# A change to a kernel

A Trainium2 kernel in raw Bass. Each change is traced through the code before it is run; then its result is given, and at the end why.

## The inputs

From the reference program:

~~~python
D_MODEL = 1024
BATCH = 1
SEQ = 1024
DEPTH = 1
HEAD_DIM = 64
DSA_HEADS = 8
IDX_HEADS = 8
IDX_DIM = 64
TOPK_MAX = 256
SWA_HEADS = 8
SWA_KV_HEADS = 2
WINDOW = 128
BLOCK = 128
MEM_TOKENS = 256
MEM_HEADS = 4
MEM_HEAD_DIM = D_MODEL // MEM_HEADS
D_MIX = (DSA_HEADS + SWA_HEADS) * HEAD_DIM
D_FF = 4 * D_MODEL
ROPE_THETA = 10000.0
LN_EPS = 1e-5
DEEPNORM_ALPHA = (2.0 * DEPTH) ** 0.25
DEEPNORM_BETA = (8.0 * DEPTH) ** -0.25
IN_SIZES = (DSA_HEADS * HEAD_DIM, HEAD_DIM, HEAD_DIM,
            IDX_HEADS * IDX_DIM, IDX_DIM, IDX_HEADS,
            SWA_HEADS * HEAD_DIM, SWA_KV_HEADS * HEAD_DIM, SWA_KV_HEADS * HEAD_DIM)
IN_COLS = sum(IN_SIZES)
kernel_name = "hymba_dsa_swa_sink_deepnorm_layer"
_drawn_inputs = setup_inputs
def setup_inputs(seed: int = 0) -> dict:
    key = jax.random.key(seed)
    ks = jax.random.split(key, 20)
    f32 = jnp.float32
    n = lambda k, shape, s: jax.random.normal(k, shape, f32) * s
    x = n(ks[0], (BATCH, SEQ, D_MODEL), 1.0)
    mem = n(ks[1], (BATCH, MEM_TOKENS, D_MODEL), 1.0)
    positions = jnp.broadcast_to(jnp.arange(SEQ, dtype=jnp.int32)[None, :], (BATCH, SEQ))
    return {
        "x": x,
        "mem": mem,
        "positions": positions,
        "w_in": n(ks[2], (DEPTH, D_MODEL, IN_COLS), D_MODEL ** -0.5),
        "b_in": n(ks[3], (DEPTH, IN_COLS), 0.01),
        "swa_sinks": n(ks[4], (DEPTH, SWA_HEADS), 0.5),
        "w_o": n(ks[5], (DEPTH, D_MIX, D_MODEL), D_MIX ** -0.5 * DEEPNORM_BETA),
        "ln1_g": 1.0 + n(ks[6], (DEPTH, D_MODEL), 0.02),
        "ln1_b": n(ks[7], (DEPTH, D_MODEL), 0.02),
        "wq_mem": n(ks[8], (DEPTH, D_MODEL, D_MODEL), D_MODEL ** -0.5),
        "wk_mem": n(ks[9], (DEPTH, D_MODEL, D_MODEL), D_MODEL ** -0.5),
        "wv_mem": n(ks[10], (DEPTH, D_MODEL, D_MODEL), D_MODEL ** -0.5),
        "wo_mem": n(ks[11], (DEPTH, D_MODEL, D_MODEL), D_MODEL ** -0.5 * DEEPNORM_BETA),
        "ln2_g": 1.0 + n(ks[12], (DEPTH, D_MODEL), 0.02),
        "ln2_b": n(ks[13], (DEPTH, D_MODEL), 0.02),
        "w_up": n(ks[14], (DEPTH, D_MODEL, D_FF), D_MODEL ** -0.5 * DEEPNORM_BETA),
        "w_down": n(ks[15], (DEPTH, D_FF, D_MODEL), D_FF ** -0.5 * DEEPNORM_BETA),
        "ln3_g": 1.0 + n(ks[16], (DEPTH, D_MODEL), 0.02),
        "ln3_b": n(ks[17], (DEPTH, D_MODEL), 0.02),
    }
def setup_inputs(seed=0):
    import zlib
    import numpy as np
    out = dict(_drawn_inputs(seed))
    spreads = {}
    factors = {'b_in': 8.0,
     'swa_sinks': 8.0,
     'ln1_g': 2.723,
     'ln1_b': 2.851,
     'ln2_g': 7.972,
     'ln2_b': 7.419,
     'ln3_g': 8.168,
     'ln3_b': 8.213}
    for name, (base, spread) in spreads.items():
        noise = np.random.default_rng([zlib.crc32(name.encode()), seed]).standard_normal(out[name].shape)
        drawn = base * np.exp(spread * noise) if base else spread * noise
        out[name] = __import__('jax').numpy.asarray(drawn.astype(out[name].dtype))
    for name, factor in factors.items():
        out[name] = (out[name] * factor).astype(out[name].dtype)
    return out
~~~

## The kernel

This version passes the check below. Parts that the changes do not touch are left out, as marked.

~~~python
import numpy as np
import concourse.bass as bass
from concourse import mybir
from concourse.alu_op_type import AluOpType as ALU
from contextlib import ExitStack
F32 = mybir.dt.float32
F32R = mybir.dt.float32r
I32 = mybir.dt.int32
U8 = mybir.dt.uint8
U16 = mybir.dt.uint16
BF16 = mybir.dt.bfloat16
ACT = mybir.ActivationFunctionType
AX = mybir.AxisListType
P = 128
SEQ = 1024
D = 1024
FF = 4096
HEAD = 64
HEADS = 8
MEM = 256
MEM_HEADS = 4
MEM_HEAD = D // MEM_HEADS
TOPK = 256
NT = SEQ // P
NK = D // P
HALF = 512
ALPHA = 2.0 ** 0.25
LN_EPS = 1e-5
SCALE = HEAD ** -0.5
MEM_SCALE = MEM_HEAD ** -0.5
IDX_SCALE = (HEAD ** -0.5) * (HEADS ** -0.5)
MASKED = -1.0e30
FIRST_TOPK_TILE = TOPK // P
V_COLS = HEADS + HEAD + 2 * HEAD
CHUNK = 2048
C_V, C_K, C_IQ, C_SQ, C_DQ = 0, 1, 2, 4, 6
C_MEM = 8
C_MIX = C_MEM + 4 * MEM_HEADS
C_G = C_MIX + 4
C_U = C_G + 4
C_MLP = C_U + 4
N_FF = FF // 256
N_CHUNKS = C_MLP + 2 * N_FF
TWO_PI = 2.0 * np.pi
PI_A = 6.28125
PI_B = float(np.float32(np.round((TWO_PI - PI_A) * 2 ** 20) / 2 ** 20))
PI_C = float(np.float32(TWO_PI - PI_A - PI_B))
ROUND = 1.5 * 2.0 ** 23
PI_DOWN = float(np.nextafter(np.float32(np.pi), np.float32(0)))
def rope_units():
    units = []
    for j, what in enumerate(("dkik", "sk")):
        units += [(C_K, j, (what, 0), hf) for hf in range(2)]
    for chunk, what in ((C_IQ, "iq"), (C_SQ, "sq"), (C_DQ, "dq")):
        for m in range(4):
            units += [(chunk + m // 2, m % 2, (what, m), hf) for hf in range(2)]
    return units
ROPE = rope_units()
N_ROPE_INDEX = 4 + 8
N_ROPE_FIRST = N_ROPE_INDEX + 4
N_ROPE_SWA = N_ROPE_INDEX + 8
BIAS_COLUMN = {("dkik", 0): 0, ("sk", 0): 1}
for _m in range(4):
    BIAS_COLUMN[("iq", _m)] = 2 + _m
    BIAS_COLUMN[("dq", _m)] = 6 + _m
    BIAS_COLUMN[("sq", _m)] = 10 + _m
HEAD_ROW = {"keys": 0, "iq": 2 * P, "D": 6 * P, "S": 10 * P}
IDX = [(i, h) for i in range(FIRST_TOPK_TILE, NT) for h in range(HEADS)]
ATT = [("S", i, h) for i in range(NT) for h in range(HEADS)]
ATT += [("D", i, h) for i in range(NT) for h in range(HEADS)]
def keys_of(unit):
    kind, i, _ = unit
    if kind == "D":
        return 0, i + 1
    return (i - 1, 2) if i else (0, 1)
A_ROPE = 0
A_MEM = A_ROPE + len(ROPE)
A_ATT = A_MEM + 10 * MEM_HEADS
A_UP = A_ATT + NT
L_ATT = 0
L_GEMM = L_ATT + len(ATT)
L_DOWN = L_GEMM + 3 * 2 * NT
T_ROT = 0
T_ATT = []
_n = T_ROT + len(ROPE)
for _u in ATT:
    T_ATT.append(_n)
    _n += (keys_of(_u)[1] + 3) // 4
T_O = _n
T_STAGE = T_O + 2 * NT
N_SEL = NT - FIRST_TOPK_TILE
WIDE = N_SEL - 2
TOP_BIT = 30
SIGN_BIT = -(1 << 31)
def wide_bit_counted(n):
    return TOP_BIT - n // 2 if n >= 0 and n % 2 == 0 and n // 2 <= TOP_BIT else None
MEM_UNIT = 4
def mem_step(n):
    first, count = 8, 10 * MEM_HEADS
    spread = NT * HEADS - first
    for use in range(count):
        if first + use * spread // count == n:
            return use
    return None
def last_uses():
    last = {}
    for r, (c, _, _, _) in enumerate(ROPE):
        last[c] = ("A", A_ROPE + r)
    for h in range(MEM_HEADS):
        for what, use in enumerate((0, 1, 5, 9)):
            last[C_MEM + 4 * h + what] = ("A", A_MEM + 10 * h + use)
    for n in range(12):
        stage, ch = divmod(n // 2, 2)
        last[C_MIX + n] = ("L", L_GEMM + 16 * stage + 8 * ch + NT - 1)
# ... lines 115 to 118 left out
LAST_USE = last_uses()
N_GEMM = 3 * 2 * NT
def transposed_at(g):
    stage, t = divmod(g - NT - 2, 2 * NT)
    return (stage, t) if 0 <= stage < 3 and 0 <= t < NT else None
def build_layer(nc, a):
    def place(name, shape, dtype, kb):
        return nc.alloc_sbuf_tensor_at(name, shape, dtype, offset=base + int(kb * 1024))
    base = (nc.sbuf_base + 63) // 64 * 64
    ctx = ExitStack()
    with ctx:
        def sem(name):
            return ctx.enter_context(nc.semaphore(name))
        def sems(name, n):
            return [sem(f"{name}{i}") for i in range(n)]
# ... lines 134 to 147 left out
        roped = [place(f"roped{s}", [P, HALF], F32, 156 + 2 * s) for s in range(2)]
        score, at = {}, 160.0
        for i in range(FIRST_TOPK_TILE, NT):
            score[i] = place(f"score{i}", [P, (i + 1) * P], F32, at)
            at += (i + 1) * P * 4 / 1024
        x_raw = [place(f"x_raw{k}", [P, SEQ], F32, (128 if k < 4 else 160) + 4 * (k % 4))
# ... lines 154 to 175 left out
        count = place("count", [P, N_SEL], F32, 204.0625)
        minus_rank = place("minus_rank", [P, N_SEL], F32, 204.09375)
        sign = place("sign", [P, N_SEL], F32, 204.125)
        trial = place("trial", [P, N_SEL], I32, 204.15625)
# ... lines 180 to 186 left out
        unread_wide = [place(f"unread_wide{s}", [P, SEQ], BF16, 97 + 4 * s) for s in range(2)]
        unread = [[place(f"unread{e}_{s}", [P, SEQ], U8, (197, 156)[e] + s) for s in range(2)] for e in range(2)]
# ... lines 189 to 219 left out
        banks = ctx.enter_context(nc.psum_tensor("banks", [P, 8 * HALF], F32))
        ring_a = [banks[:, s * HALF:(s + 1) * HALF] for s in range(2)]
        ring_l = [banks[:, (1 + s) * 2 * HALF:(2 + s) * 2 * HALF] for s in range(2)]
# ... lines 223 to 225 left out
        i_full, i_free = sems("i_full", 4), sems("i_free", 4)
# ... lines 227 to 229 left out
        def freed(eng, sem2, n):
            if n >= 2:
                eng.wait_ge(sem2[n % 2], n // 2)
        def filled(eng, sem2, n):
            eng.wait_ge(sem2[n % 2], n // 2 + 1)
        def emptied(eng, sem2, n):
            eng.wait_ge(sem2[n % 2], n // 2 + 1)
        def chunk_used(eng, c):
            if c == C_V:
                eng.wait_ge(v_full, NT)
                return
            ring, n = LAST_USE[c]
            filled(eng, a_full if ring == "A" else l_full, n)
        swa_out = [ring_l[s][:, HALF:] for s in range(2)]
        def indexed(eng, sem4, n):
            eng.wait_ge(sem4[n % 4], n // 4 + 1)
        def attended(eng, tile):
            if tile < NT:
                eng.wait_ge(swa_full, tile + 1)
            else:
                filled(eng, a_full, A_ATT + tile - NT)
        def normalised(eng, tile):
            if tile < NT:
                eng.wait_ge(swa_free, tile + 1)
            else:
                emptied(eng, a_free, A_ATT + tile - NT)
        def multiplied(eng, n):
            if n % HEADS == HEADS - 1:
                attended(eng, n // HEADS)
            else:
                eng.wait_ge(pv_done, n // HEADS * (HEADS - 1) + n % HEADS + 1)
# ... lines 261 to 288 left out
        trial_ready = sem("trial_ready")
        wide_counted = sem("wide_counted")
# ... lines 291 to 306 left out
        qk_dram = nc.dram_tensor("qk_dram", [2, 14 * P, SEQ], F32, kind="Internal").ap()
        g_dram = nc.dram_tensor("g_dram", [NK, P, D], F32, kind="Internal").ap()
        u_dram = nc.dram_tensor("u_dram", [NK, P, D], F32, kind="Internal").ap()
        CONSTS = [("ident", ident), ("rot", rot), ("swa_mask", swa_mask), ("causal", causal),
                  ("bias_qk", bias_qk)]
        N_CONSTS = len(CONSTS) + 2
        def slot_of(c):
            return c % 2 if c < C_MIX else (c - C_MIX) % 4
        def columns_of(c):
            return NK * V_COLS if c == C_V else CHUNK
# ... lines 317 to 334 left out
            def load_gb(n):
                sp.dma_start(gamma[:], a["gamma"][n].partition_broadcast(P)).then_inc(gb_in, 16)
                sp.dma_start(beta[:], a["beta"][n].partition_broadcast(P)).then_inc(gb_in, 16)
# ... lines 338 to 357 left out
            def mem_unit(c):
                use = 10 * ((c - C_MEM) // 4) + (0, 1, 5, 9)[(c - C_MEM) % 4]
                return next(n for n in range(NT * HEADS) if mem_step(n) == use)
            def load_keys():
                for s in range(2):
                    sp.wait_ge(qk_stored[s], 32 * 2)
                for j in range(4):
                    for part, key in enumerate((key_hi[j], key_lo[j])):
                        for half in range(2):
                            sp.dma_start(key[half * HEAD:(half + 1) * HEAD, :].bitcast(F32),
                                         qk_dram[part, j * HEAD:(j + 1) * HEAD, :]).then_inc(keys_in, 16)
# ... lines 369 to 433 left out
        def _(pe):
            def exact(dst, parts, first=True, final=True):
                for n, (lh, ll, rh, rl) in enumerate(parts):
                    pe.matmul(dst, lh, rh, start=(first and n == 0), stop=False)
                    pe.matmul(dst, lh, rl, start=False, stop=False)
                    last = pe.matmul(dst, ll, rh, start=False, stop=(final and n == len(parts) - 1))
                return last
            def parts_of(c, k):
                s, n = slot_of(c), columns_of(c)
                return [w[s][:, 0:n].rearrange("p (k n) -> p k n", k=k) for w in (w_hi, w_lo)]
# ... lines 444 to 467 left out
            def rotate(r):
                n = T_ROT + r
                if r == 0:
                    pe.wait_ge(v_done, NT)
                if r == N_ROPE_FIRST:
                    for n0 in range(len(IDX) - 3, len(IDX)):
                        indexed(pe, i_free, n0)
                pe.wait_ge(consts_in, 16 * N_CONSTS)
                emptied(pe, a_free, A_ROPE + r)
                freed(pe, t_free, n)
                pe.matmul(ring_t[n % 2][:], rot[:], q_raw[r % 2][:], start=True, stop=True)\
                    .then_inc(t_full[n % 2], 1)
            def project_and_rotate(r0, r1):
                for r in range(r0, r1 + 1):
                    if r < r1:
                        project(r)
                    if r > r0:
                        rotate(r - 1)
            def split_scores(dst, q, key, k0, width):
                for lo in range(0, width, HALF):
                    hi = min(lo + HALF, width)
                    pe.matmul(dst[:, lo:hi], q, key_hi[key][:, k0 + lo:k0 + hi], start=True, stop=False)
                    mm = pe.matmul(dst[:, lo:hi], q, key_lo[key][:, k0 + lo:k0 + hi], start=False, stop=True)
                return mm
            def index_scores(n):
                i, h = IDX[n]
                j = n // HEADS
                pe.wait_ge(keys_in, 16 * 16)
                pe.wait_ge(q_in[j % 3], 32 * (j // 3 + 1))
                if n == 0:
                    emptied(pe, a_free, A_ROPE + N_ROPE_FIRST - 2)
                    emptied(pe, a_free, A_ROPE + N_ROPE_FIRST - 1)
                elif n == 3:
                    emptied(pe, t_free, T_ROT + N_ROPE_FIRST - 2)
                    emptied(pe, t_free, T_ROT + N_ROPE_FIRST - 1)
                elif n >= 4:
                    indexed(pe, i_free, n - 4)
                split_scores(ring_i[n % 4], q_tile[j % 3][:, h, :], 1, 0, (i + 1) * P)\
                    .then_inc(i_full[n % 4], 1)
            def memory_product(use):
# ... lines 508 to 510 left out
                if use == 0:
                    pe.wait_ge(mem_lo_done, 1)
                pe.wait_ge(w_ready, C_MEM + 4 * h + (what if what < 2 else 2 + (what - 2) // 4) + 1)
                freed(pe, a_free, m)
                dst = ring_a[m % 2]
                if what < 2:
                    wh, wl = parts_of(C_MEM + 4 * h + what, NK)
                    for j in range(2):
                        col = slice(j * P, (j + 1) * P)
                        mm = exact(dst[:, j * MEM:(j + 1) * MEM],
                                   [(wh[:, k, col], wl[:, k, col], mem_hi[:, k, :], mem_lo[:, k, :])
                                    for k in range(NK)])
                elif what < 6:
                    emptied(pe, a_free, n)
                    wh, wl = parts_of(C_MEM + 4 * h + 2, 2)
                    for j in range(2):
                        col = slice((2 * (what - 2) + j) * P, (2 * (what - 2) + j + 1) * P)
                        mm = exact(dst[:, j * MEM:(j + 1) * MEM],
                                   [(wh[:, k, col], wl[:, k, col], kv_hi[0][:, k, :], kv_lo[0][:, k, :])
                                    for k in range(2)])
                else:
                    emptied(pe, a_free, n + 1)
                    wh, wl = parts_of(C_MEM + 4 * h + 3, 2)
                    mt, half = divmod(what - 6, 2)
                    row = slice(mt * P, (mt + 1) * P)
                    col = slice(half * HALF, (half + 1) * HALF)
                    mm = exact(dst[:], [(kv_hi[1][:, k, row], kv_lo[1][:, k, row], wh[:, k, col], wl[:, k, col])
                                        for k in range(2)])
                mm.then_inc(a_full[m % 2], 1)
            def scores(n):
                kind, i, h = ATT[n]
                k0, nk = keys_of(ATT[n])
                key = 0 if kind == "D" else 2 + h // (HEADS // 2)
                j = NT - FIRST_TOPK_TILE + n // HEADS
                pe.wait_ge(q_in[j % 3], 32 * (j // 3 + 1))
                m = L_ATT + n
                freed(pe, l_free, m)
                if nk * P > HALF:
                    normalised(pe, NT - 1)
                split_scores(ring_l[m % 2], q_tile[j % 3][:, h, :], key, k0 * P, nk * P)\
                    .then_inc(l_full[m % 2], 1)
            def turn_probs(n):
                nk = keys_of(ATT[n])[1]
                pe.wait_ge(prob_done, n + 1)
                for g in range((nk + 3) // 4):
                    m = T_ATT[n] + g
                    freed(pe, t_free, m)
                    for j in range(4 * g, min(4 * g + 4, nk)):
                        mm = pe.transpose(ring_t[m % 2][:, (j % 4) * P:(j % 4 + 1) * P],
                                          prob[n % 2][:, j * P:(j + 1) * P], ident[:])
                    mm.then_inc(t_full[m % 2], 1)
            def times_values(n):
                kind, i, h = ATT[n]
                k0, nk = keys_of(ATT[n])
                if kind == "S":
                    dst, done = swa_out[i % 2], swa_full
                    if h == 0 and i >= 2:
                        normalised(pe, i - 2)
                else:
# ... lines 570 to 581 left out
            def turn_tile(n, block_of):
                for g in range(2):
                    freed(pe, t_free, n + g)
                    for j in range(4):
                        mm = pe.transpose(ring_t[(n + g) % 2][:, j * P:(j + 1) * P],
                                          block_of(4 * g + j), ident[:])
                    mm.then_inc(t_full[(n + g) % 2], 1)
            def turn_o(t):
                normalised(pe, t)
                normalised(pe, NT + t)
                turn_tile(T_O + 2 * t, lambda k: h_buf[:, t, k * P:(k + 1) * P])
            def turn_result(stage, t):
                n = T_STAGE + 2 * (stage * NT + t)
                if stage == 1:
                    pe.wait_ge(mem_prob_done, NT + t + 1)
                    turn_tile(n, lambda k: p_store[:, t, k * P:(k + 1) * P] if k < 4
                              else p_work[t % 2][:, (k - 4) * P:(k - 3) * P])
                else:
                    pe.wait_ge(ln_done, (stage // 2) * NT + t + 1)
                    turn_tile(n, lambda k: h_buf[:, t, k * P:(k + 1) * P])
            def act_split(stage, t):
                n = T_O + 2 * t if stage == 0 else T_STAGE + 2 * ((stage - 1) * NT + t)
                emptied(pe, t_free, n)
                emptied(pe, t_free, n + 1)
            def product(g):
# ... lines 607 to 612 left out
                for kh in range(2):
                    wh, wl = parts_of(c + kh, 4)
                    mm = exact(ring_l[n % 2][:, 0:HALF],
                               [(act_hi[:, t, 4 * kh + k, :], act_lo[:, t, 4 * kh + k, :],
                                 wh[:, k, :], wl[:, k, :]) for k in range(4)],
# ... lines 618 to 634 left out
            def down(u):
# ... lines 636 to 639 left out
                for tt in range(4):
# ... lines 641 to 643 left out
                    for half in range(2):
                        col = slice(half * HALF, (half + 1) * HALF)
                        mm = exact(ring_l[n % 2][:, col],
                                   [(hid_hi[u % 2][:, j, tok], hid_lo[u % 2][:, j, tok],
                                     wh[:, j, col], wl[:, j, col]) for j in range(2)])
                    mm.then_inc(l_full[n % 2], 1)
            project_and_rotate(0, N_ROPE_FIRST)
            for n in range(len(IDX)):
                index_scores(n)
            project_and_rotate(N_ROPE_FIRST, len(ROPE))
            for n in range(len(ATT) + 3):
                if n < len(ATT):
# ... lines 656 to 678 left out
        def _(act):
# ... lines 680 to 688 left out
            def add_bias(r):
                n = A_ROPE + r
                filled(act, a_full, n)
                if r >= 2:
                    act.wait_ge(rope_done, r - 1)
                b = BIAS_COLUMN[ROPE[r][2]]
                act.activation(q_raw[r % 2][:], ring_a[n % 2][:], ACT.Identity,
                               bias=bias_qk[:, b:b + 1]).then_inc(a_free[n % 2], 1)
            def round_roped(r):
                act.wait_ge(rope_done, r + 1)
                if r >= 2:
                    act.wait_ge(qk_stored[r % 2], 32 * (r // 2))
                act.activation(q_hi[r % 2][:], roped[r % 2][:], ACT.Copy).then_inc(q_rounded, 1)
            def store_roped(r):
                _, _, what, hf = ROPE[r]
                row = BIAS_COLUMN[what] * P
                tok = slice(hf * HALF, (hf + 1) * HALF)
                act.wait_ge(q_rounded, r + 1)
                act.wait_ge(q_split, r + 1)
                act.dma_start(qk_dram[0, row:row + P, tok], q_hi[r % 2][:].bitcast(F32)).then_inc(qk_stored[r % 2], 16)
                act.dma_start(qk_dram[1, row:row + P, tok], roped[r % 2][:])\
                    .then_inc(qk_stored[r % 2], 16)
            def evacuate(r0, r1):
                for r in range(r0, r1 + 2):
                    if r < r1:
                        add_bias(r)
                    if r0 <= r - 1 < r1:
                        round_roped(r - 1)
                    if r0 <= r - 2:
                        store_roped(r - 2)
            evacuate(0, N_ROPE_FIRST)
            for n in range(len(IDX)):
                width = (IDX[n][0] + 1) * P
                indexed(act, i_full, n)
                act.activation(ring_i[n % 4][:, 0:width], ring_i[n % 4][:, 0:width], ACT.Relu)\
                    .then_inc(relu_done, 1)
            evacuate(N_ROPE_FIRST, len(ROPE))
            act.wait_ge(rope_done, len(ROPE))
            def round_mem():
                act.wait_ge(mem_in, 16)
                act.activation(mem_hi[:], mem_raw[:], ACT.Copy).then_inc(mem_hi_done, 1)
                for s in range(2):
                    act.wait_ge(qk_stored[s], 16 * len(ROPE))
            def move_memory(use):
                h, what = divmod(use, 10)
                m = A_MEM + use
                filled(act, a_full, m)
                if what < 2:
# ... lines 737 to 754 left out
            def exp_unit(n):
                width = keys_of(ATT[n])[1] * P
                emptied(act, l_free, L_ATT + n)
                if n >= 2:
                    filled(act, t_full, T_ATT[n - 1] - 1)
                act.activation(prob[n % 2][:, 0:width], logit[n % 2][:, 0:width], ACT.Exp, scale=-1.0,
                               bias=neg_max[:, n:n + 1], accum_out=sums[:, n:n + 1]).then_inc(prob_done, 1)
            def move_probs(n):
                nk = keys_of(ATT[n])[1]
                if n >= 2:
                    multiplied(act, n - 2)
                for g in range((nk + 3) // 4):
                    m = T_ATT[n] + g
                    filled(act, t_full, m)
                    w = min(4, nk - 4 * g) * P
                    act.activation(prob_t[n % 2][:, g * HALF:g * HALF + w], ring_t[m % 2][:, 0:w],
                                   ACT.Copy).then_inc(t_free[m % 2], 1)
            def exp_sinks(tile):
                act.wait_ge(sink_sum, tile + 1)
                act.activation(sink_exp[:], sink_exp[:], ACT.Exp).then_inc(sink_done, 1)
            def count_wide(k):
                act.wait_ge(trial_ready, TOP_BIT - k + 1)
                if k == TOP_BIT:
                    chunk_used(act, C_MEM - 1)
                else:
                    act.wait_ge(wide_counted, (TOP_BIT - k) * (N_SEL - WIDE))
                for c in range(WIDE, N_SEL):
                    i = FIRST_TOPK_TILE + c
                    act.activation(unread_wide[c - WIDE][:, 0:(i + 1) * P], score[i][:], ACT.Sign,
                                   bias=trial[:, c:c + 1].bitcast(F32), accum_out=count[:, c:c + 1])\
                        .then_inc(wide_counted, 1)
            for n in range(len(ATT) + 2):
                if n == MEM_UNIT:
                    round_mem()
                if mem_step(n - 1) is not None:
                    move_memory(mem_step(n - 1))
                if 0 <= n - 1 < len(ATT):
                    exp_unit(n - 1)
                if 0 <= n - 2:
                    move_probs(n - 2)
                last = n - 3
                if last % HEADS == HEADS - 1 and 0 <= last and ATT[last][0] == "S":
                    exp_sinks(last // HEADS)
                if wide_bit_counted(n) is not None:
                    count_wide(wide_bit_counted(n))
            def round_groups(n, t):
                for g in range(2):
                    filled(act, t_full, n + g)
                    act.activation(act_hi[:, t, 4 * g:4 * g + 4, :], ring_t[(n + g) % 2][:], ACT.Copy)\
                        .then_inc(hi_done, 1)
            def load_x(g):
                ch, t = divmod(g, NT)
                if g >= 2:
                    emptied(act, l_free, L_GEMM + g - 2)
                act.dma_start(x_res[g % 2][:], a["x"][t][:, ch * HALF:(ch + 1) * HALF])\
                    .then_inc(x_res_in[g % 2], 16)
            def root(n):
                act.wait_ge(bn_done, n + 1)
                act.activation(std[n % 2][:], mean_var[n % 2][:, 1:2], ACT.Sqrt, bias=eps[:])\
                    .then_inc(std_done, 1)
            normalised(act, 2 * NT - 1)
            load_x(0)
            load_x(1)
            round_groups(T_O, 0)
            round_groups(T_O + 2, 1)
            for g in range(N_GEMM):
                stage, ch, t = g // (2 * NT), g // NT % 2, g % NT
                if stage == 1:
                    dst = p_store[:, t, :] if ch == 0 else p_work[t % 2][:]
                    act.wait_ge(mem_bias_done, g - 2 * NT + 1)
                    if ch == 1 and t >= 2:
                        filled(act, t_full, T_STAGE + 2 * (NT + t - 2) + 1)
                    n = L_GEMM + g
                    for hh in range(2):
                        col = slice(hh * MEM, (hh + 1) * MEM)
                        e = act.activation(dst[:, col], ring_l[n % 2][:, col], ACT.Exp, scale=MEM_SCALE,
                                           bias=mem_bias[g % 2][:, hh:hh + 1],
                                           accum_out=mem_sum[g % 2][:, hh:hh + 1])
                    e.then_inc(l_free[n % 2], 1)
                if g + 2 < NT:
                    round_groups(T_O + 2 * (g + 2), g + 2)
                if stage == 0 and g + 2 < 2 * NT:
                    load_x(g + 2)
                if stage != 1 and ch == 1:
                    root(stage // 2 * NT + t)
                if transposed_at(g):
                    s, tt = transposed_at(g)
                    round_groups(T_STAGE + 2 * (s * NT + tt), tt)
            def rectify(u):
                for j in range(2):
                    q = 2 * u + j
                    filled(act, a_full, A_UP + q)
                    if q >= 2:
                        act.wait_ge(hid_ready, q - 1)
                    act.activation(relu_buf[q % 2][:], ring_a[(A_UP + q) % 2][:], ACT.Relu)\
                        .then_inc(a_free[(A_UP + q) % 2], 1)
            def round_hidden(u):
                for j in range(2):
                    q = 2 * u + j
                    act.wait_ge(sq_done, q + 1)
                    act.activation(hid_hi[u % 2][:, j, :], relu_buf[q % 2][:], ACT.Copy)\
                        .then_inc(hid_hi_done, 1)
# ... lines 857 to 869 left out
        def _(dve):
            steps = [0]
            def chain(ins):
                steps[0] += 1
                ins.then_inc(dve_step, 1)
                dve.wait_ge(dve_step, steps[0])
            def then(ins):
                steps[0] += 1
                ins.then_inc(dve_step, 1)
                return steps[0]
# ... lines 880 to 903 left out
            def rope(r):
                hf = ROPE[r][3]
                n = T_ROT + r
                tok = slice(hf * HALF, (hf + 1) * HALF)
                if r == 0:
                    dve.wait_ge(trig_done, 2)
                else:
                    dve.wait_ge(rope_done, r)
                if r >= 2:
                    dve.wait_ge(qk_stored[r % 2], 32 * (r // 2))
                emptied(dve, a_free, A_ROPE + r)
                c1 = then(dve.tensor_tensor(roped[r % 2][:], q_raw[r % 2][:], cos[:, tok], ALU.mult))
                filled(dve, t_full, n)
                dve.tensor_tensor(rot_part[:], ring_t[n % 2][:], sin[:, tok], ALU.mult)\
                    .then_inc(t_free[n % 2], 1)
                dve.wait_ge(dve_step, c1)
                emptied(dve, t_free, n)
                dve.tensor_tensor(roped[r % 2][:], roped[r % 2][:], rot_part[:], ALU.add).then_inc(rope_done, 1)
            def split_roped(r):
                dve.wait_ge(q_rounded, r + 1)
                dve.tensor_tensor(roped[r % 2][:].bitcast(F32R), roped[r % 2][:], q_hi[r % 2][:].bitcast(F32), ALU.subtract)\
                    .then_inc(q_split, 1)
            def rotate_and_split(r0, r1, us):
                for r in range(r0, r1 + 1):
                    if r < r1:
                        rope(r)
                    if r > r0:
                        split_roped(r - 1)
                    if r < r1 - 1:
                        select_for(us)
            def index_sum(n):
                i, h = IDX[n]
                width = (i + 1) * P
                dve.wait_ge(relu_done, n + 1)
                src, w = ring_i[n % 4][:, 0:width], v_all[:, i, h:h + 1]
                if h == 0:
                    dve.wait_ge(v_done, NT)
                    dve.tensor_scalar(score[i][:], src, w, None, ALU.mult).then_inc(i_free[n % 4], 1)
                else:
                    indexed(dve, i_free, n - 1)
                    dve.scalar_tensor_tensor(out=score[i][:], in0=src, scalar=w, in1=score[i][:],
                                             op0=ALU.mult, op1=ALU.add).then_inc(i_free[n % 4], 1)
                if h == HEADS - 1:
                    indexed(dve, i_free, n)
                    chain(dve.tensor_scalar(score[i][:], score[i][:], IDX_SCALE, None, ALU.mult))
                    own = slice(i * P, width)
                    chain(dve.tensor_tensor(score[i][:, own], score[i][:, own], causal[:, P:2 * P], ALU.add))
            def select_keys():
                groups = [(0, WIDE - 1), (WIDE - 1, WIDE)]
                written = []
                def tally(c, compare, limit, start):
                    if len(written) >= 2:
                        dve.wait_ge(dve_step, written[-2])
                    i = FIRST_TOPK_TILE + c
                    width = (i + 1) * P
                    dst = unread[place_now[0]][len(written) % 2][:, 0:width]
                    written.append(then(dve.tensor_scalar(dst, score[i][:], limit, start, compare, ALU.add,
                                                          accum_out=count[:, c:c + 1])))
                    return 0.19 + width / 937.0
                for c in range(N_SEL):
                    yield tally(c, ALU.is_ge, 0.0, None), None
                dve.wait_ge(dve_step, written[-1])
                chain(dve.tensor_scalar(negative[:], count[:], float(TOPK), None, ALU.is_lt))
                last = then(dve.tensor_scalar(sign[:], negative[:], -2.0, 1.0, ALU.mult, ALU.add))
                for c in range(N_SEL):
                    width = (FIRST_TOPK_TILE + c + 1) * P
                    ranked = then(dve.tensor_scalar(minus_rank[:, c:c + 1], negative[:, c:c + 1],
                                                    float(2 * TOPK - 1 - width), -float(TOPK),
                                                    ALU.mult, ALU.add))
                dve.wait_ge(dve_step, last)
                for c in range(N_SEL):
                    i = FIRST_TOPK_TILE + c
                    last = then(dve.tensor_scalar(score[i][:], score[i][:], sign[:, c:c + 1], None, ALU.mult))
                    yield 0.06 + (i + 1) * P / 1700.0, None
                dve.wait_ge(dve_step, last)
                narrow, wide = slice(0, WIDE), slice(WIDE, N_SEL)
                for c in range(WIDE, N_SEL):
                    then(dve.tensor_scalar(offset[:, c:c + 1], minus_rank[:, c:c + 1], 2.0,
                                           float((FIRST_TOPK_TILE + c + 1) * P), ALU.mult, ALU.add))
                top = TOP_BIT
                then(dve.memset(trial[:, narrow], 1 << top))
                then(dve.memset(trial_next[:, narrow], 3 << (top - 1)))
                then(dve.memset(trial_next[:, wide], SIGN_BIT + (3 << (top - 1))))
                dve.wait_ge(dve_step, steps[0])
                dve.memset(trial[:, wide], SIGN_BIT + (1 << top)).then_inc(trial_ready, 1)
                small = []
                def take_back(g, k):
                    lo, hi = groups[g]
                    counted = written[-1]
                    def find():
                        dve.wait_ge(dve_step, counted)
                        found[g] = then(dve.tensor_scalar(refused[:, lo:hi], count[:, lo:hi], 0.0,
                                                          float(1 << k), ALU.is_lt, ALU.mult))
                    def apply():
                        dve.wait_ge(dve_step, found[g])
                        src = trial_next if k else trial
                        ready[g] = then(dve.tensor_tensor(trial[:, lo:hi], refused[:, lo:hi], src[:, lo:hi],
                                                          ALU.bitwise_xor))
                    def prepare():
                        if k >= 2:
                            dve.wait_ge(dve_step, ready[g])
                            then(dve.tensor_scalar(trial_next[:, lo:hi], trial[:, lo:hi], 1 << (k - 2), None,
                                                   ALU.bitwise_xor))
# ... lines 1007 to 1025 left out
                for c in range(N_SEL):
                    while c == WIDE and not wide_set[0]:
                        yield 1e9, None
                    if c == WIDE:
                        dve.wait_ge(trial_ready, TOP_BIT + 2)
                        found = trial_next[:, wide]
                        chain(dve.tensor_scalar(found, trial[:, wide], SIGN_BIT, None, ALU.bitwise_xor))
# ... lines 1033 to 1038 left out
                        chain(dve.tensor_tensor(level[:, wide], level[:, wide], found, ALU.subtract))
                        chain(dve.scalar_tensor_tensor(out=level[:, wide], in0=count[:, wide], scalar=0.0,
                                                       in1=level[:, wide], op0=ALU.is_ge, op1=ALU.mult))
                        chain(dve.tensor_tensor(level[:, wide], level[:, wide], found, ALU.add))
                        chain(dve.tensor_tensor(threshold[:, wide], sign[:, wide], level[:, wide], ALU.mult))
                    i = FIRST_TOPK_TILE + c
                    width = (i + 1) * P
                    col = slice(c, c + 1)
                    limit, rank, tie = threshold[:, col], tie_rank[:, 0:width], is_tie[:, 0:width]
                    chain(dve.tensor_scalar(score[i][:], score[i][:], sign[:, col], None, ALU.mult))
                    yield width / 1700.0, None
                    cost = tally(c, ALU.is_gt, limit, None)
                    dve.wait_ge(dve_step, written[-1])
                    chain(dve.tensor_scalar(ties[:, col], count[:, col], -1.0, float(TOPK), ALU.mult, ALU.add))
                    yield cost + 0.3, None
                    chain(dve.tensor_scalar(tie, score[i][:], limit, None, ALU.is_equal))
                    yield width / 1700.0, None
                    chain(dve.tensor_tensor_scan(rank, tie, tie, 0.0, ALU.add, ALU.bypass))
# ... lines 1057 to 1059 left out
                    yield width / 900.0, None
                    chain(dve.scalar_tensor_tensor(out=score[i][:], in0=score[i][:], scalar=limit, in1=tie,
                                                   op0=ALU.is_lt, op1=ALU.max))
                    yield width / 900.0, None
                    chain(dve.tensor_scalar(score[i][:], score[i][:], MASKED, None, ALU.mult))
                    yield width / 1700.0, i
            pending = []
            wide_set = [False]
            prepared = [0]
            def set_wide(k):
                wide = slice(WIDE, N_SEL)
                at = {}
                def weigh():
                    dve.wait_ge(wide_counted, (TOP_BIT - k + 1) * (N_SEL - WIDE))
                    at["level"] = then(dve.tensor_tensor(level[:, wide], count[:, wide], offset[:, wide],
                                                         ALU.add))
                def find():
                    dve.wait_ge(dve_step, at["level"])
                    at["found"] = then(dve.tensor_scalar(refused[:, wide], level[:, wide], 0.0,
                                                         float(1 << k), ALU.is_lt, ALU.mult))
                def apply():
                    dve.wait_ge(dve_step, max(at["found"], prepared[0]))
                    src = trial_next if k else trial
                    dve.tensor_tensor(trial[:, wide], refused[:, wide], src[:, wide], ALU.bitwise_xor)\
                        .then_inc(trial_ready, 1)
                    if k == 0:
                        wide_set[0] = True
                def prepare():
                    if k >= 2:
                        dve.wait_ge(trial_ready, TOP_BIT - k + 2)
                        prepared[0] = then(dve.tensor_scalar(trial_next[:, wide], trial[:, wide], 1 << (k - 2),
                                                             None, ALU.bitwise_xor))
                return [weigh, find, apply, prepare]
            place_now = [0]
            selection = select_keys()
            selected = set(range(FIRST_TOPK_TILE))
            def select_for(us):
                while us > 0 and len(selected) < NT:
                    cost, tile = next(selection, (1e9, None))
                    us -= cost
                    if tile is not None:
                        selected.add(tile)
                    if pending:
                        pending.pop(0)()
            def select_until(i):
                while i not in selected:
                    tile = next(selection)[1]
                    if tile is not None:
                        selected.add(tile)
            rotate_and_split(0, N_ROPE_FIRST, 0)
            for n in range(len(IDX)):
                index_sum(n)
            rotate_and_split(N_ROPE_FIRST, len(ROPE), 3.2)
            def split_mem():
                dve.wait_ge(mem_hi_done, 1)
                dve.tensor_tensor(mem_lo[:], mem_raw[:], mem_hi[:].bitcast(F32), ALU.subtract)\
                    .then_inc(mem_lo_done, 1)
                for s in range(2):
                    dve.wait_ge(qk_stored[s], 16 * len(ROPE))
                dve.wait_ge(dve_step, steps[0])
                place_now[0] = 1
            def split_memory(use):
                h, kv = divmod(use, 10)
                if kv < 2:
                    m = A_MEM + use
                    dve.wait_ge(kv_hi_done, 2 * h + kv + 1)
                    dve.tensor_tensor(kv_lo[kv][:], ring_a[m % 2][:], kv_hi[kv][:].bitcast(F32),
                                      ALU.subtract).then_inc(a_free[m % 2], 1)
            def mask_logits(n):
# ... lines 1129 to 1135 left out
                else:
                    mask = causal[:, 2 * P - width:] if i < FIRST_TOPK_TILE else score[i][:]
                    start = 3.0e38
                m = L_ATT + n
                filled(dve, l_full, m)
                if n >= 2:
                    dve.wait_ge(prob_done, n - 1)
                dve.tensor_tensor_reduce(logit[n % 2][:, 0:width], ring_l[m % 2][:, 0:width], mask,
                                         -SCALE, start, ALU.add, ALU.min, neg_max[:, n:n + 1])\
                    .then_inc(l_free[m % 2], 1)
            def add_sinks(tile):
                emptied(dve, l_free, L_ATT + tile * HEADS + HEADS - 1)
                if tile:
                    normalised(dve, tile - 1)
                dve.tensor_tensor(sink_exp[:], neg_max[:, tile * HEADS:(tile + 1) * HEADS], sinks[:],
                                  ALU.add).then_inc(sink_sum, 1)
# ... lines 1152 to 1169 left out
                                  src.rearrange("p (h d) -> p h d", h=HEADS),
                                  inv_sum[:].rearrange("p (h o) -> p h o", o=1)
                                  .to_broadcast([P, HEADS, HEAD]), ALU.mult).then_inc(free, 1)
            for n in range(len(ATT) + 4):
                if n < len(ATT):
                    mask_logits(n)
                if n == MEM_UNIT:
                    split_mem()
                last = n - 2
                if last >= 0 and last % HEADS == HEADS - 1 and last < NT * HEADS:
                    add_sinks(last // HEADS)
                last = n - 4
                if last >= 0 and last % HEADS == HEADS - 1:
                    normalise(last // HEADS)
                if mem_step(n - 1) is not None:
                    split_memory(mem_step(n - 1))
                if wide_bit_counted(n - 2) is not None:
                    pending.extend(set_wide(wide_bit_counted(n - 2)))
                select_for(1.5)
                while pending:
                    pending.pop(0)()
            def low_groups(n, t, count):
                for g in range(2):
                    dve.wait_ge(hi_done, count + g + 1)
                    dve.tensor_tensor(act_lo[:, t, 4 * g:4 * g + 4, :], ring_t[(n + g) % 2][:],
                                      act_hi[:, t, 4 * g:4 * g + 4, :].bitcast(F32), ALU.subtract)\
                        .then_inc(t_free[(n + g) % 2], 1)
            def moments(n, t):
                for half in range(2):
                    c = then(dve.bn_stats(bn[n % 2][:, half, :], h_buf[:, t, half * HALF:(half + 1) * HALF]))
                dve.wait_ge(dve_step, c)
                dve.bn_aggr(mean_var[n % 2][:], bn[n % 2][:]).then_inc(bn_done, 1)
            def norm(n, t):
                dve.wait_ge(bn_done, n + 1)
                if n:
                    dve.wait_ge(ln_done, n)
                c1 = then(dve.tensor_scalar(var_eps[:], mean_var[n % 2][:, 1:2], LN_EPS, None, ALU.add))
                dve.wait_ge(gb_in, 32 * (n // NT + 1))
                dve.wait_ge(std_done, n + 1)
# ... lines 1209 to 1219 left out
            def mem_probs(g):
                ch, t = divmod(g - 2 * NT, NT)
                dst = p_store[:, t, :] if ch == 0 else p_work[t % 2][:]
                emptied(dve, l_free, L_GEMM + g)
                if g > 2 * NT:
                    dve.wait_ge(mem_prob_done, g - 2 * NT)
                chain(dve.reciprocal(mem_inv[:], mem_sum[g % 2][:]))
                view = dst.rearrange("p (h m) -> p h m", h=2)
                dve.tensor_tensor(view, view, mem_inv[:].rearrange("p (h o) -> p h o", o=1)
                                  .to_broadcast([P, 2, MEM]), ALU.mult).then_inc(mem_prob_done, 1)
            low_groups(T_O, 0, 0)
            low_groups(T_O + 2, 1, 2)
            for g in range(N_GEMM + 2):
# ... lines 1233 to 1237 left out
                if stage == 0:
                    dve.wait_ge(x_res_in[g % 2], 16 * (g // 2 + 1))
                    dve.scalar_tensor_tensor(out=h_buf[:, t, col], in0=x_res[g % 2][:], scalar=ALPHA,
                                             in1=ring_l[n % 2][:, 0:HALF], op0=ALU.mult, op1=ALU.add)\
                        .then_inc(l_free[n % 2], 1)
                elif stage == 1:
                    if g >= 2 * NT + 2:
                        dve.wait_ge(mem_bias_done, g - 2 * NT - 1)
                    chain(dve.tensor_reduce(mem_max[g % 2][:],
                                            ring_l[n % 2][:, 0:HALF].rearrange("p (h m) -> p h m", h=2),
                                            AX.X, ALU.max))
                    dve.tensor_scalar(mem_bias[g % 2][:], mem_max[g % 2][:], -MEM_SCALE, None, ALU.mult)\
                        .then_inc(mem_bias_done, 1)
                elif stage == 2:
                    dve.wait_ge(ln_done, t + 1)
                    dve.scalar_tensor_tensor(out=h_buf[:, t, col], in0=h_buf[:, t, col], scalar=ALPHA,
                                             in1=ring_l[n % 2][:, 0:HALF], op0=ALU.mult, op1=ALU.add)\
                        .then_inc(l_free[n % 2], 1)
                if stage in (0, 2) and ch == 1:
                    emptied(dve, l_free, n)
                    moments(stage // 2 * NT + t, t)
# ... lines 1259 to 1270 left out
            def square(u):
                for j in range(2):
                    q = 2 * u + j
                    emptied(dve, a_free, A_UP + q)
                    dve.tensor_tensor(relu_buf[q % 2][:], relu_buf[q % 2][:], relu_buf[q % 2][:], ALU.mult)\
                        .then_inc(sq_done, 1)
                for j in range(2):
                    q = 2 * u + j
                    dve.wait_ge(hid_hi_done, q + 1)
                    dve.tensor_tensor(hid_lo[u % 2][:, j, :], relu_buf[q % 2][:],
                                      hid_hi[u % 2][:, j, :].bitcast(F32), ALU.subtract)\
                        .then_inc(hid_ready, 1)
# ... lines 1283 to 1306 left out
INPUTS = ("x", "x_t", "mem_t", "positions", "w_v", "w_k", "w_iq", "w_dq", "w_sq", "bias_qk", "bias_v", "sinks",
          "wk_mem", "wv_mem", "wq_mem", "wo_mem", "w_o", "w_up", "w_down", "gamma", "beta",
          "ident", "rot", "swa_mask", "causal", "inv_freq")
def k_tiles(w):
    return np.ascontiguousarray(w.reshape(-1, P, w.shape[1]).transpose(1, 0, 2))
def lay_out(x, mem, positions, w_in, b_in, swa_sinks, w_o, ln1_g, ln1_b, wq_mem, wk_mem, wv_mem, wo_mem,
# ... lines 1313 to 1352 left out
    g["inv_freq"] = np.tile(inv, P // (HEAD // 2)).reshape(P, 1)
    return {n: np.ascontiguousarray(g[n]) for n in INPUTS}
def kernel(**inputs):
# ... lines 1356 to 1359 left out
    for name, array in lay_out(**{n: np.asarray(v) for n, v in inputs.items()}).items():
        arrays[f"{name}_dram"] = array
        aps[name] = nc.dram_tensor(f"{name}_dram", array.shape, mybir.dt.from_np(array.dtype),
                                   kind="ExternalInput").ap()
    aps["out"] = nc.dram_tensor("out_dram", (NT, P, D), F32, kind="ExternalOutput").ap()
# ... lines 1365 to 1368 left out
~~~

## The check

Each version is built for the chip and then run in the instruction-level simulator with its race detector on. The run must end, and the outputs must be finite and agree with the reference within bounds. A version can fail by a data race, a semaphore race, a deadlock, NaN or inf, wrong values, a read of memory that it has not written, or a refusal by the build. The simulator fills memory that was never written with NaN and refuses most reads of bytes that still belong to an earlier tile.

## Change 1, to the kernel above

~~~diff
--- before.py
+++ after.py
@@ -59,6 +59,7 @@
 N_ROPE_INDEX = 4 + 8
 N_ROPE_FIRST = N_ROPE_INDEX + 4
 N_ROPE_SWA = N_ROPE_INDEX + 8
+WIDE_UNIT = N_ROPE_FIRST + 3
 BIAS_COLUMN = {("dkik", 0): 0, ("sk", 0): 1}
 for _m in range(4):
     BIAS_COLUMN[("iq", _m)] = 2 + _m
@@ -92,8 +93,12 @@
 WIDE = N_SEL - 2
 TOP_BIT = 30
 SIGN_BIT = -(1 << 31)
+def wide_bits_beside_rope(r):
+    bit = TOP_BIT - 2 * (r - WIDE_UNIT)
+    return (bit, bit - 1) if WIDE_UNIT <= r < len(ROPE) else None
 def wide_bit_counted(n):
-    return TOP_BIT - n // 2 if n >= 0 and n % 2 == 0 and n // 2 <= TOP_BIT else None
+    bit = TOP_BIT - 2 * (len(ROPE) - WIDE_UNIT) - n // 4
+    return bit if n >= 0 and n % 4 == 0 and bit >= 0 else None
 MEM_UNIT = 4
 def mem_step(n):
     first, count = 8, 10 * MEM_HEADS
@@ -545,6 +550,8 @@
                 pe.wait_ge(q_in[j % 3], 32 * (j // 3 + 1))
                 m = L_ATT + n
                 freed(pe, l_free, m)
+                if n == 0:
+                    pe.wait_ge(wide_counted, 2 * (len(ROPE) - WIDE_UNIT) * (N_SEL - WIDE))
                 if nk * P > HALF:
                     normalised(pe, NT - 1)
                 split_scores(ring_l[m % 2], q_tile[j % 3][:, h, :], key, k0 * P, nk * P)\
@@ -708,12 +715,29 @@
                 act.dma_start(qk_dram[0, row:row + P, tok], q_hi[r % 2][:].bitcast(F32)).then_inc(qk_stored[r % 2], 16)
                 act.dma_start(qk_dram[1, row:row + P, tok], roped[r % 2][:])\
                     .then_inc(qk_stored[r % 2], 16)
+            def count_wide(k, unread):
+                act.wait_ge(trial_ready, TOP_BIT - k + 1)
+                if k == TOP_BIT:
+                    for n0 in range(len(IDX) - 4, len(IDX)):
+                        indexed(act, i_free, n0)
+                else:
+                    act.wait_ge(wide_counted, (TOP_BIT - k) * (N_SEL - WIDE))
+                for c in range(WIDE, N_SEL):
+                    i = FIRST_TOPK_TILE + c
+                    act.activation(unread[c - WIDE][:, 0:(i + 1) * P], score[i][:], ACT.Sign,
+                                   bias=trial[:, c:c + 1].bitcast(F32), accum_out=count[:, c:c + 1])\
+                        .then_inc(wide_counted, 1)
             def evacuate(r0, r1):
                 for r in range(r0, r1 + 2):
+                    bits = wide_bits_beside_rope(r)
                     if r < r1:
                         add_bias(r)
+                    if bits:
+                        count_wide(bits[0], ring_l)
                     if r0 <= r - 1 < r1:
                         round_roped(r - 1)
+                    if bits:
+                        count_wide(bits[1], ring_l)
                     if r0 <= r - 2:
                         store_roped(r - 2)
             evacuate(0, N_ROPE_FIRST)
@@ -772,17 +796,6 @@
             def exp_sinks(tile):
                 act.wait_ge(sink_sum, tile + 1)
                 act.activation(sink_exp[:], sink_exp[:], ACT.Exp).then_inc(sink_done, 1)
-            def count_wide(k):
-                act.wait_ge(trial_ready, TOP_BIT - k + 1)
-                if k == TOP_BIT:
-                    chunk_used(act, C_MEM - 1)
-                else:
-                    act.wait_ge(wide_counted, (TOP_BIT - k) * (N_SEL - WIDE))
-                for c in range(WIDE, N_SEL):
-                    i = FIRST_TOPK_TILE + c
-                    act.activation(unread_wide[c - WIDE][:, 0:(i + 1) * P], score[i][:], ACT.Sign,
-                                   bias=trial[:, c:c + 1].bitcast(F32), accum_out=count[:, c:c + 1])\
-                        .then_inc(wide_counted, 1)
             for n in range(len(ATT) + 2):
                 if n == MEM_UNIT:
                     round_mem()
@@ -796,7 +809,9 @@
                 if last % HEADS == HEADS - 1 and 0 <= last and ATT[last][0] == "S":
                     exp_sinks(last // HEADS)
                 if wide_bit_counted(n) is not None:
-                    count_wide(wide_bit_counted(n))
+                    if n == 0:
+                        chunk_used(act, C_MEM - 1)
+                    count_wide(wide_bit_counted(n), unread_wide)
             def round_groups(n, t):
                 for g in range(2):
                     filled(act, t_full, n + g)
@@ -927,9 +942,18 @@
                 for r in range(r0, r1 + 1):
                     if r < r1:
                         rope(r)
+                    bits = wide_bits_beside_rope(r)
+                    if bits:
+                        pending.extend(set_wide(bits[0]))
                     if r > r0:
                         split_roped(r - 1)
-                    if r < r1 - 1:
+                    if bits:
+                        select_for(us / 3)
+                        flush()
+                        pending.extend(set_wide(bits[1]))
+                        select_for(us / 3)
+                        flush()
+                    elif r < r1:
                         select_for(us)
             def index_sum(n):
                 i, h = IDX[n]
@@ -1101,6 +1125,9 @@
                         selected.add(tile)
                     if pending:
                         pending.pop(0)()
+            def flush():
+                while pending:
+                    pending.pop(0)()
             def select_until(i):
                 while i not in selected:
                     tile = next(selection)[1]
@@ -1185,9 +1212,8 @@
                     split_memory(mem_step(n - 1))
                 if wide_bit_counted(n - 2) is not None:
                     pending.extend(set_wide(wide_bit_counted(n - 2)))
-                select_for(1.5)
-                while pending:
-                    pending.pop(0)()
+                select_for(1.3)
+                flush()
             def low_groups(n, t, count):
                 for g in range(2):
                     dve.wait_ge(hi_done, count + g + 1)
~~~

### Trace

1. The hunks, in order.
- Constants: `WIDE_UNIT = N_ROPE_FIRST + 3`.
- `wide_bits_beside_rope` is new and `wide_bit_counted` is rewritten. They decide which bit of the wide threshold search runs at which step.
- PE `scores`: a wait on `wide_counted` at `n == 0`, before `ring_l` is written.
- ACT `count_wide` moves up, takes its dump buffer as an argument, and at the top bit waits on `i_free` instead of `chunk_used`.
- ACT `evacuate`: two `count_wide` calls per late rope unit, dumping into `ring_l`.
- ACT attention loop: `chunk_used(act, C_MEM - 1)` at `n == 0`, then `count_wide(..., unread_wide)`.
- DVE `rotate_and_split`: `set_wide` for two bits per late unit, with smaller `select_for` budgets and `flush`.
- DVE: `flush` is defined; the attention loop uses `select_for(1.3)` and `flush()`.

2. Bit schedule. `ROPE` has 4 + 3*8 = 28 units. `N_ROPE_FIRST` is 16 and `WIDE_UNIT` is 19. Unit 19 gives (30, 29), unit 23 gives (22, 21), unit 27 gives (14, 13). That is 9 units and 18 bits. The new `wide_bit_counted` gives 30 - 18 - n//4: 12 at n = 0, 6 at n = 24, 0 at n = 48. Bits 30 to 0 appear once each, descending, so the schedule is complete.

3. PE wait. `N_SEL` is 6 and `WIDE` is 4, so each bit gives two `wide_counted` increments. The PE waits for 2 * 9 * 2 = 36, exactly the 18 bits counted beside rope. All increments come from ACT, in sequence. The count is consistent.

4. Is `ring_l` free as a dump? `ring_l[0]` is columns 1024 to 2047 of `banks` (banks 2 and 3) and `ring_l[1]` is 2048 to 3071 (banks 4 and 5). The lines defining `ring_i` are left out. The waits of `index_scores` fit slots that share those banks: n == 0 waits on `a_free`, n == 3 on `t_free`. At the top bit ACT waits on `i_free` for the last four index scores, numbers 44 to 47, which covers all four slots whichever banks they hold. The outputs are F32 elements of PSUM written by ScalarE, and 4-byte writes there are allowed by the Trainium skill's page on PSUM. Widths 896 and 1024 fit in 1024 columns. The first later PE writer, `scores(0)`, waits for 36. `project` is left out in part, but `add_bias` reads its result from `ring_a`, and `rotate` writes `ring_t`.

5. Does DVE publish the first trial before it is wanted? The generator must reach `.then_inc(trial_ready, 1)` on the wide memset. Budget at unit 16 is 3.2: tallies cost 0.600, 0.736, 0.873, 1.010, and the budget ends at -0.019 after four. Unit 17: 1.146 and 1.283 leave 0.771; the sign products cost 0.286, 0.361, 0.436 and end it. Unit 18: 0.512, 0.587, 0.662 leave 1.439, so the generator goes on through the memsets. `trial_ready` reaches 1 in DVE's unit 18, before unit 19. `score[6]` and `score[7]` were finished by `dve.wait_ge(dve_step, last)`, and `offset` is written ahead of the memsets.

6. Does the pairing of ACT and DVE at unit 19 make progress? ACT's program for r = 19 is now:
   - `add_bias(19)`
   - `count_wide(30, ring_l)`
   - `round_roped(18)`
   - `count_wide(29, ring_l)`
   - `store_roped(17)`

   DVE's program for r = 19 is:
   - `rope(19)`
   - queue `set_wide(30)`
   - `split_roped(18)`
   - `select_for`, `flush`
   - queue `set_wide(29)`, `select_for`, `flush`

7. ACT side. `add_bias(19)` needs `rope_done` 18, met by `rope(17)`. `count_wide(30)` needs `trial_ready` 30 - 30 + 1 = 1, met in step 5, and raises `wide_counted` to 2. `round_roped(18)` needs `rope_done` 19, met by `rope(18)`, and `qk_stored[0]` at 32 * 9 = 288. The even stores 0, 2, ..., 16 are nine; `store_roped(16)` was issued in ACT's r = 18 pass, so this is met. Then `count_wide(29)` waits `act.wait_ge(trial_ready, TOP_BIT - k + 1)`, that is 2.

8. Who raises `trial_ready` to 2? The printed increments are the initial memset and `apply` inside `set_wide`. `apply` for bit 30 is appended by `pending.extend(set_wide(bits[0]))` in DVE's unit 19, after `rope(19)` has been emitted, and is popped later still in `select_for` or `flush`. So the second increment stands behind every wait of `rope(19)` in DVE's stream.

9. What does `rope(19)` wait for? `dve.wait_ge(qk_stored[r % 2], 32 * (r // 2))` gives `qk_stored[1] >= 32 * 9 = 288`. Each store adds 16 twice, so nine odd stores are needed: 1, 3, 5, 7, 9, 11, 13, 15 and 17. `evacuate(0, 16)` runs to r = 17 and stores up to 15. Unit 17 is stored when `evacuate(16, 28)` reaches r = 19, by `store_roped(r - 2)`, the last call of that pass. Before it, `qk_stored[1]` stands at 256.

10. The cycle follows. DVE stands in `rope(19)` until `store_roped(17)` lands. ACT issues `store_roped(17)` only after `count_wide(29)`, whose first line waits for `trial_ready` 2. DVE raises that only after `rope(19)`. Could the store slip past the wait? It is `act.dma_start`, in ACT's own program after that wait; the Trainium skill's DMA page says a DMA's semaphore waits happen on the issuing sequencer before dispatch, so nothing of it starts while ACT is held. Could another increment fill the 32 missing counts? The printed `qk_stored` increments are only those two in `store_roped`; the rest of the SP block is partly left out, and its printed part only waits on these semaphores.

11. Was the old order free of this? At r = 19 ACT ran `add_bias(19)`, `round_roped(18)`, `store_roped(17)`. The store waits `q_split` 18, given by `split_roped(17)` in DVE's unit 18. No wait there depended on `rope(19)`. The edge is therefore new, made by placing `count_wide(bits[1], ring_l)` before `store_roped(r - 2)`.

12. Remaining places. The PE is then stuck too: its later rotations need `t_free` and `a_free` from the halted pair. At n = 0 of attention, `chunk_used(act, C_MEM - 1)` still guards the first write to `unread_wide`. The `i_free` waits at the top bit close the move to an earlier time. `elif r < r1` adds a selection call at a unit only where no bits exist; units 19 to 27 all have bits and r = 28 is excluded, so nothing extra runs there.

13. Weighing. The arithmetic of bits, the PE wait of 36, the PSUM dump and the first trial all hold. The cycle of steps 7 to 10 depends on semaphore counts and program order alone, so it occurs on every schedule, at rope unit 19, before any output. The forecast is that the run stops with ACT waiting on `trial_ready` 2 and DVE waiting on `qk_stored[1]` 288.

Verdict before the run: it deadlocks (chance of passing: 3 in 100).

### Result

The version deadlocked.

~~~text
DeadlockException: Deadlock detected!
simulate(): machine quiescent with 5 timeline(s) still parked — deadlock:
  Core 0: ACT waits for DVE, DVE waits for ACT.
  Core 0: ACT is stuck at I-10237 (EventSemaphore, just before kernel.py:727): trial_ready (Sem160) is 1 and must be >= 2. DVE I-12571 (TensorTensor, kernel.py:1107) would add 1, but comes 15 instructions after I-12545, where DVE is stuck; 30 more instructions would add to it.
  Core 0: DVE is stuck at I-12545 (EventSemaphore, just before kernel.py:930): qk_stored1 (Sem125) is 256 and must be >= 288. ACT I-10242 (DMACopy, kernel.py:715) would add 16, but comes 4 instructions after I-10237, where ACT is stuck; 11 more instructions would add to it.
  Core 0: PE is stuck at I-1993 (EventSemaphore, just before kernel.py:483): a_free0 (Sem118) is 10 and must be >= 11. ACT I-10246 (Activation, kernel.py:702) would add 1, but comes 7 instructions after I-10237, where ACT is stuck; 59 more instructions would add to it.
  Core 0: PL is stuck at I-531 (EventSemaphore, just before kernel.py:433): raw_in0 (Sem145) is 64 and must be >= 80. SP I-275 (DMACopy, kernel.py:417) would add 16, but comes 9 instructions after I-261, where SP is stuck; 29 more instructions would add to it.
  Core 0: SP is stuck at I-261 (EventSemaphore, just before kernel.py:360): qk_stored0 (Sem124) is 288 and must be >= 320. ACT I-10260 (DMACopy, kernel.py:715) would add 16, but comes 17 instructions after I-10237, where ACT is stuck; 9 more instructions would add to it.
~~~

## Trying a fix

Steps 7 to 10 already found this fault. ACT, at `trial_ready` 1 of 2, holds back `store_roped(17)`; DVE, at `qk_stored1` 256 of 288, needs that store before it reaches `apply`. The store must precede `count_wide(bits[1], ring_l)`; the PE, PL and SP lines of the message trace back to ACT.

~~~diff
--- before.py
+++ after.py
@@ -737,8 +737,8 @@
                     if r0 <= r - 1 < r1:
                         round_roped(r - 1)
+                    if r0 <= r - 2:
+                        store_roped(r - 2)
                     if bits:
                         count_wide(bits[1], ring_l)
-                    if r0 <= r - 2:
-                        store_roped(r - 2)
             evacuate(0, N_ROPE_FIRST)
             for n in range(len(IDX)):
~~~

At unit 19 the store needs only `q_rounded` 18 and `q_split` 18, both from earlier passes. `rope(19)` then proceeds and `apply` raises `trial_ready` to 2 for bit 29. At unit 20, bit 28 needs `trial_ready` 3, raised in DVE's unit 19; the pattern repeats to unit 27. Counts and the PE wait of 36 stay. The main risk is a race or bank overlap, resting on left-out lines, that the deadlock hid; the printed waits speak against one. Chance of passing: 88 in 100.

The patched version passed the check.

The run confirms that the reordered store removes the deadlock and that the check finds no second fault; the patched version was not run on a chip. The patch cures the cycle and gives up no part of the change: both counts stay in the pass, and only `count_wide(bits[1], ring_l)` now follows the store's waits. Directly after `add_bias(r)`, ahead of both counts, is another place for `store_roped(r - 2)` by the printed waits.

## Why change 1 failed

The rule comes from the code and the message: a wait makes a cycle when the partner's instruction that would satisfy it stands behind a wait of the partner, and that second wait needs an instruction which the first engine issues only after its own wait.

In the original kernel the store also came last, but no wait on `trial_ready` stood before it in `evacuate`. A chip would hang too, since the DMA page of the Trainium skill places a DMA's semaphore wait on the issuing sequencer, before dispatch.

The trace in hindsight. Steps 7 to 10 decided it, and they hold. Step 5 holds as well: `trial_ready` standing at 1 fits its account that the memset was reached before unit 19.

Step 4 inferred the banks of `ring_i` from waits, since its definition is left out; the verdict did not rest on that. The patched version leaves the `ring_l` dump, the wait of 36 and the bit schedule as change 1 wrote them, and they pass the check together, though no run tested each alone.

To carry over. When a wait on a partner engine is inserted into a software-pipelined loop, list what this engine issues after it, in the same trip and in later ones, and check whether the partner needs any of that before the instruction that satisfies the wait.
